# A change to a kernel

A Trainium2 kernel in Tile. Each change is traced through the code before it is run; then its result is given, and at the end why.

## The inputs

From the reference program:

~~~python
D_MODEL = 1024
BATCH = 1
SEQ = 256
DEPTH = 1
CHUNK = 64
EPS = 1e-6
RWKV_HEAD = 64
RWKV_HEADS = 8
RWKV_WIDTH = RWKV_HEADS * RWKV_HEAD
DECAY_LORA = 64
ICLR_LORA = 64
GATE_LORA = 128
GN_EPS = 64e-5
MLSTM_HEADS = 4
MLSTM_DK = 64
MLSTM_DV = 128
MLSTM_QK = MLSTM_HEADS * MLSTM_DK
MLSTM_WIDTH = MLSTM_HEADS * MLSTM_DV
CONV_WIDTH = 4
GATE_SOFTCAP = 15.0
MIX_WIDTH = RWKV_WIDTH + MLSTM_WIDTH
RWKV_COLS = 3 * RWKV_WIDTH + DECAY_LORA + ICLR_LORA + GATE_LORA
MLSTM_COLS = 2 * MLSTM_QK + 2 * MLSTM_WIDTH + 2 * MLSTM_HEADS
IN_COLS = RWKV_COLS + MLSTM_COLS
N_GROUPS = 4
EXPERTS_PER_GROUP = 8
N_EXPERTS = N_GROUPS * EXPERTS_PER_GROUP
TOP_K = 2
D_EXPERT = 256
DEPTH_2 = 2
N_EVEN = (DEPTH_2 + 1) // 2
N_ODD = DEPTH_2 // 2
GLA_HEADS = 4
GLA_DK = 64
GLA_DV = 128
GLA_RANK = 16
GLA_TAU = 16.0
GLA_CHUNK = 64
GLA_QK = GLA_HEADS * GLA_DK
GLA_V = GLA_HEADS * GLA_DV
SWA_HEADS = 8
SWA_KV_HEADS = 2
SWA_HEAD_DIM = 64
SWA_GROUP = SWA_HEADS // SWA_KV_HEADS
WINDOW = 128
def setup_inputs(seed=0):
    out = dict(first_inputs(seed))
    for name, value in second_inputs(seed + 1).items():
        if name != "x":
            out[name + "_2"] = value
    return out
def setup_inputs(seed=0):
    import zlib
    import numpy as np
    out = dict(_drawn_inputs(seed))
    spreads = {}
    factors = {'ada_b': 4.535,
     'mix_norm_w': 8.0,
     'rwkv_w_up': 25.304,
     'rwkv_k_k': 200.0,
     'rwkv_k_a': 4.478,
     'rwkv_gn_w': 64.0,
     'rwkv_gn_b': 200.0,
     'mlstm_conv_b': 200.0,
     'mlstm_i_b': 64.0,
     'mlstm_hn_w': 64.0,
     'ffn_norm_w': 34.528,
     'moe_b_group': 64.0,
     'moe_b_router': 64.0,
     'final_norm_w': 2.718,
     'gla_b_gate_2': 8.0,
     'gla_norm_w_2': 23.933,
     'attn_sinks_2': 200.0,
     'rwkv_w0': 8.0,
     'mlstm_conv_w': 8.0,
     'mlstm_f_b': 8.0,
     'ada_b_2': 2.956,
     'rel_bias_2': 20.594,
     'pool_scale_2': 5.947}
    for name, (base, spread) in spreads.items():
        noise = np.random.default_rng([zlib.crc32(name.encode()), seed]).standard_normal(out[name].shape)
        drawn = base * np.exp(spread * noise) if base else spread * noise
        out[name] = __import__('jax').numpy.asarray(drawn.astype(out[name].dtype))
    for name, factor in factors.items():
        out[name] = (out[name] * factor).astype(out[name].dtype)
    return out
~~~

## The kernel

This version passes the check below. Parts that the changes do not touch are left out, as marked.

~~~python
from contextlib import ExitStack
import numpy as np
import concourse.bass as bass
import concourse.tile as tile
from concourse import mybir
from concourse._compat import with_exitstack
F32 = mybir.dt.float32
F32R = mybir.dt.float32r
BF16 = mybir.dt.bfloat16
U32 = mybir.dt.uint32
I32 = mybir.dt.int32
AF = mybir.ActivationFunctionType
ALU = mybir.AluOpType
AX = mybir.AxisListType
PSUM = bass.MemoryType.PSUM
T = 256
D = 1024
EPS = 1e-6
GN_EPS = 64e-5
DECAY = float(np.exp(-0.5))
NEG = -1e30
LEVELS = (16, 32)
NWSLOT = 8
NSPLIT = 3
LOAD = 2.91
NT4 = 28
CAP = 32
MOE_AHEAD = 12
ENDS = 3
FB, KO = 1, 1
FA, F1, KA = 1, 0, 1
G1 = 1
PA, PB, PF = (0, 1, 2), (), (6, 6)
BIG1, BIG2 = (), (0,)
XO = 1
W8 = 2
W9 = 0
XS = 1
LD = 1
W7 = 2
E4N, E5N, E6, EP, AH = 2, 0, 2, 1, 3
# ... lines 42 to 48 stand in the diff
R5 = 0
R6 = 0
E5 = 3
GM = -1
VC = 2
WA = 9
EX = 1
CAT = (0, 1)
REUSE = 28
W1 = 4
W2 = 2
W3 = 0
W4 = 0
HB = 0
LB = 0
E3 = 0
E4 = 0
W5 = 0
W6 = 0
N1 = 99
E1, E2 = 9, 4
BAND = 143
VEC_ROWS = [
    ("rwkv_mu", 14), ("rwkv_w0", 4), ("rwkv_a0", 4), ("rwkv_k_k", 4),
    ("rwkv_k_a", 4), ("rwkv_r_k", 4), ("rwkv_gn_w", 4), ("rwkv_gn_b", 4), ("mlstm_conv_w", 16),
    ("mlstm_conv_b", 4), ("mlstm_hn_w", 4),
    ("norm_w_2", 32), ("gla_b_gate_2", 2), ("gla_norm_w_2", 1), ("pool_scale_2", 8),
    ("final_norm_w", 8), ("final_norm_w_2", 8),
]
VEC_OFF = {}
_o = 0
for _n, _r in VEC_ROWS:
    VEC_OFF[_n] = _o
    _o += _r
assert _o <= 128
def shape_constants():
    parts = []
    off = {}
    def put(name, a):
        a = np.asarray(a, np.float32)
        full = np.zeros((128, a.shape[1]), np.float32)
        full[: a.shape[0]] = a
        off[name] = (sum(p.shape[1] for p in parts), a.shape[1])
        parts.append(full)
    i = np.arange(128)
    j64 = np.arange(64)
    put("ident", np.eye(128))
    same = (i[:, None] // 64 == i[None, :] // 64).astype(np.float32)
    put("hsel", (i[:, None] // 64 == np.arange(2)[None, :]).astype(np.float32))
    put("late", np.zeros((128, 0)))
    rst = np.ones((128, T), np.float32)
    rst[:, ::64] = 0.0
    put("reset64", rst)
    put("negmask", np.where(i[:, None] <= np.arange(T)[None, :], 0.0, NEG))
    put("triu", (i[:, None] <= i[None, :]).astype(np.float32))
    put("striu", (i[:, None] < i[None, :]).astype(np.float32))
    put("iota32", np.broadcast_to(np.arange(32), (128, 32)))
    put("slots", np.broadcast_to(np.where(np.arange(32) < CAP, np.arange(32), -7), (128, 32)))
    put("quarter", (i[:, None] // 32 == np.arange(4)[None, :]).astype(np.float32))
    dist = np.arange(128)
    big = 16 + (np.log(np.maximum(dist, 1) / 16.0) / np.log(8.0) * 16).astype(np.int32)
    bucket = np.where(dist < 16, dist, np.minimum(big, 31))
    put("ident_rev", np.eye(128)[::-1])
    put("first", np.zeros((128, 0)))
    put("bd", same)
    put("bdc", np.eye(128) - same / 64.0)
    s = (i % 64)[:, None]
    t = j64[None, :]
    strict = (t > s).astype(np.float32)
    incl = (t >= s).astype(np.float32)
    put("mask_si", np.concatenate([strict, incl], 1))
    put("eye64", (t == s).astype(np.float32))
    low = np.arange(16)[None, :] > np.arange(16)[:, None]
    put("neg_low16", np.broadcast_to(-low.astype(np.float32).reshape(1, 256), (128, 256)))
    for l in LEVELS:
        put(f"lev{l}", ((s // (2 * l) == t // (2 * l)) & (s // l < t // l)).astype(np.float32))
    put("buckets", (np.arange(32)[:, None] == bucket[None, :]).astype(np.float32))
    put("gla_mask", incl)
    put("pool", np.zeros((128, 0)))
    for w in (2, 4, 8, 16):
        t = np.arange(BAND)[None, :]
        d = t - i[:, None]
        win = ((d >= 0) & (d < w)).astype(np.float32)
        put(f"band{w}", win / np.float32(w) - (d == 0))
        t = t[:, :16]
        put(f"head{w}", win[:, :16] / np.minimum(t + 1, w).astype(np.float32) - (d[:, :16] == 0))
    return np.concatenate(parts, 1), off
CONST, COFF = shape_constants()
NEARLY, NLATE, NCONST = (COFF[n][0] for n in ("late", "first", "pool"))
class Net:
    def __init__(self, ctx, tc, I, const, out, dbg=None):
        self.tc, self.nc, self.I, self.out = tc, tc.nc, I, out
        self.dbg = dbg or {}
        self.cpool = ctx.enter_context(tc.tile_pool(name="const", bufs=1))
        self.wpool = ctx.enter_context(tc.tile_pool(name="wslots", bufs=NWSLOT))
        self.spool = ctx.enter_context(tc.tile_pool(name="wsplit", bufs=NSPLIT))
        self.tpool = ctx.enter_context(tc.tile_pool(name="work", bufs=NT4))
        self.mpool = ctx.enter_context(tc.tile_pool(name="misc", bufs=2))
# ... lines 147 to 153 stand in the diff
        self.vectors = N1
    def mm(self, out, lhsT, rhs, **kw):
        n = 1
        for d in out.shape[1:]:
            n *= d
        self.now += max(n * (4 if rhs.dtype == F32 else 1) / 2400.0, 0.055) * self.mm_scale
        return self.nc.tensor.matmul(out, lhsT, rhs, **kw)
    def later(self, name, gen, lane=0):
        self.lanes[lane].append((name, gen))
    def step(self, lane):
        name, gen = self.lanes[lane][0]
        if next(gen, None) is None:
            self.done.add(name)
            self.lanes[lane].pop(0)
    def mark(self, s):
        if "marks" in self.dbg:
            self.dbg["marks"].append((round(self.now, 1), round(self.loaded, 1), s))
    def arrival(self):
        n = len(self.freed) - NWSLOT
        return max(self.loaded, self.freed[n] if n >= 0 else 0.0) + LOAD
    def fill(self, gap):
        end = self.now + gap
        self.side_step()
        n = 0
        while self.now < end:
# ... lines 179 to 184 stand in the diff
                self.turns += 1
            elif loaded:
                self.step(1)
                self.vectors -= 1
                self.turns = 0
            else:
                break
        self.now = max(self.now, end)
    def side_step(self):
        if self.side and next(self.side, None) is None:
            self.side = None
    def warm(self, n, after=None):
        if n:
            p = self.ps("pwarm")
            if after is not None:
                self.mm(p[0:after.shape[1], 0:1], after, self.ones[:, 0:1], start=True, stop=True)
            for _ in range(n):
                self.nc.tensor.matmul(p.rearrange("p (k n) -> p k n", k=4), self.ident_r,
                                      self.ident_r[:, None, :].to_broadcast([128, 4, 128]), start=True, stop=True)
    def more(self, n):
        for _ in range(n):
            if self.lanes[1]:
# ... lines 207 to 213 stand in the diff
        st = ExitStack()
        for i in ins:
            st.enter_context(self.tc.issue_after(getattr(i, "ins", i)))
        return st
    def dump(self, name, t, idx=None):
        if name in self.dbg:
            d = self.dbg[name]
            self.nc.gpsimd.dma_start(d if idx is None else d[idx], t)
    def dump_x(self, name):
        for a in range(2):
            self.dump(name, self.x[a], (slice(None), a))
    def c(self, name):
        o, n = COFF[name]
        return self.cs[:, o:o + n] if o < NLATE else self.first[:, o - NLATE:o - NLATE + n]
    res, half_ins, big = {}, {}, False
    def ps(self, name, tag="mm"):
        return self.psum.tile([128, 512], F32, name=name, tag=tag, bufs={"mm": 7, "ada": 1}[tag])
    def t4(self, name, dt=F32):
        return self.tpool.tile([128, 1024], dt, name=name, tag="t4")
    def t1(self, name, n=256, dt=F32, bufs=2):
        return self.mpool.tile([128, n], dt, name=name, tag=f"t{n}", bufs=bufs)
    def vec(self, name, j=0):
        o = VEC_OFF[name] + j
        return self.vcol[:, o:o + 1]
    def slot(self):
        self.loaded = self.arrival()
        self.freed.append(self.loaded)
        return self.wpool.tile([128, 2048], F32, name="w", tag="w")
    def used(self, waits=True):
        self.freed[-1] = max(self.now, self.loaded + 2.0)
        if waits:
            self.now = self.freed[-1]
    def split(self, w, perm=None):
        nc = self.nc
        h, l = (self.t4(n, F32R) if self.big else self.spool.tile([128, 1024], F32R, name=n, tag=n) for n in ("wh", "wl"))
        if perm is None:
            nc.scalar.copy(h, w)
            self.split_ins = nc.vector.tensor_sub(l, w, h)
        else:
            (src, dst), n = perm, 1024 // 512
            for i in range(n):
                s = slice(i * 512, (i + 1) * 512)
                nc.scalar.copy(dst(h[:, s]), src(w[:, s]))
                nc.vector.tensor_sub(dst(l[:, s]), src(w[:, s]), dst(h[:, s]))
        return h, l
    def setup(self):
        nc, I = self.nc, self.I
        cp = self.cpool
        ccol = cp.tile([128, 2, 8], F32, name="ccol")
        nc.scalar.dma_start(ccol[:, 0], I["c"].rearrange("o (p j) -> p (o j)", j=8))
        nc.scalar.dma_start(ccol[:, 1], I["c_2"].rearrange("o (p j) -> p (o j)", j=8))
        self.x = [self.t4("x") for _ in range(2)]
        for a in range(2):
            nc.scalar.dma_start(self.x[a], I["x"][0, a * 128:(a + 1) * 128])
        self.cs = cp.tile([128, NLATE], F32, name="cs")
        nc.scalar.dma_start(self.cs[:, :NEARLY], self.const_ap[:, :NEARLY])
        bias_rows = self.t4("bias_rows")
        self.bias_rows = bias_rows[0:36, 0:512]
        nc.scalar.dma_start(self.bias_rows[0:12, :], I["ada_b"].rearrange("o (r q) -> (o r) q", q=512))
        nc.scalar.dma_start(self.bias_rows[12:36, :], I["ada_b_2"].rearrange("l s (r q) -> (l s r) q", q=512))
        p = self.ps("pbias")
        for q in range(4):
            nc.tensor.transpose(p[:, q * 36:(q + 1) * 36], self.bias_rows[:, q * 128:(q + 1) * 128],
                                self.c("ident")[0:36, 0:36])
        self.ident_r = cp.tile([128, 128], F32R, name="ident_r")
        nc.vector.tensor_copy(self.ident_r, self.c("ident"))
        self.biasT = cp.tile([128, 4, 36], F32, name="biasT")
        nc.vector.tensor_copy(self.biasT, p[:, 0:144].rearrange("p (q r) -> p q r", q=4))
        self.mixw = bias_rows[0:8, 640:768]
        nc.scalar.dma_start(self.mixw, I["mix_norm_w"].rearrange("o (r q) -> (o r) q", q=128))
        self.fnr = bias_rows[0:8, 768:896]
        nc.scalar.dma_start(self.fnr, I["ffn_norm_w"].rearrange("o (r q) -> (o r) q", q=128))
        vr = self.vr = bias_rows[:, 512:640]
        nc.vector.memset(vr[64:128, :], 0.0)
        one = cp.tile([128, 1], F32, name="one")
        nc.vector.memset(one, 1.0)
        self.ones = one.to_broadcast([128, 128])
        self.mhalf = cp.tile([128, 1], F32, name="mhalf")
        nc.vector.memset(self.mhalf, -0.5)
        sg = cp.tile([128, 2, 8], F32, name="csg")
# ... lines 294 to 299 left out
        nc, I = self.nc, self.I
# ... lines 301 to 378 left out
    def ada_load(self, srcs, k):
        n = 2048 // len(srcs)
        w = self.slot()
        for i, ap in enumerate(srcs):
            self.nc.sync.dma_start(w[:, i * n:(i + 1) * n], ap.rearrange("(p j) n -> j p n", j=8)[k])
        self.small_loads()
        return w
    def ada_steps(self, which, srcs, rows, name, out, rowwise=False):
        nc = self.nc
        acc = self.ps("pada", "ada")
        for k in range(8):
            w = self.ada_load(srcs, k)
            for j in range(4):
                nc.tensor.matmul(acc[32 * j:32 * j + 32, :], self.csil[:, which, k:k + 1].to_broadcast([128, 32]),
                                 w[:, j * 512:(j + 1) * 512], start=(k == 0), stop=(k == 7))
            self.used()
            self.now += 1.0
            if k < 7:
                yield 2.9
        self.ada_cols(acc, rows, name, out, rowwise)
        yield 2.9
    def ada_half(self, half, m):
        nc = self.nc
        acc = self.ps("pada", "ada")
        src = self.I["ada_w"][0][:, 0:2048].rearrange("(p j) (s h n) -> h p j s n", j=8, s=2, h=2)[half]
        W = []
        for k in range(0, 8, 2):
            w = self.slot().rearrange("p (j s n) -> p j s n", j=2, s=2)
            for j in range(2):
                nc.sync.dma_start(w[:, j], src[:, k + j])
            if half == 0:
                self.small_loads()
            W.append(w)
        yield
        for k, v in zip(range(0, 8, 2), W):
            for j in range(2):
                for s in range(2):
                    r = 64 * s + 32 * j
                    nc.tensor.matmul(acc[r:r + 32, :], self.csil[:, 0, k + j:k + j + 1].to_broadcast([128, 32]),
                                     v[:, j, s], start=(k == 0), stop=(k == 6))
            yield
        t = self.t4("adas")
        s = t[:, 0:512]
        nc.vector.tensor_copy(s, acc)
        p = self.ps("padt")
        for q in range(4):
            nc.tensor.transpose(p[:, q * 128:(q + 1) * 128], s[:, q * 128:(q + 1) * 128], self.c("ident"))
        mh = m.rearrange("p (i h q) -> p h q i", i=2, h=2)[:, half]
        nc.vector.tensor_add(mh, p.rearrange("p (q r) -> p q r", r=128)[:, :, 0:128:64], self.biasT[:, :, half:4:2])
        nc.vector.tensor_add(mh, mh, p.rearrange("p (q r) -> p q r", r=128)[:, :, 32:128:64])
    def ada_cols(self, p, rows, name, out, rowwise=False):
        nc = self.nc
        t = self.t4("adas")
        s = t[:, 0:512]
        nc.vector.tensor_copy(s, p)
        m = out["m"] = self.cpool.tile([128, 16], F32, name=name)
        p = self.ps("padt")
        for q in range(4):
            nc.tensor.transpose(p[:, q * 128:(q + 1) * 128], s[:, q * 128:(q + 1) * 128], self.c("ident"))
        for i, r0 in enumerate(rows):
            nc.vector.tensor_add(m[:, 8 * i:8 * i + 8].rearrange("p (j q) -> p q j", q=4),
                                 p.rearrange("p (q r) -> p q r", r=128)[:, :, 64 * i:64 * i + 64:32],
                                 self.biasT[:, :, r0:r0 + 2])
        if rowwise:
            m = out["rows"] = self.cpool.tile([128, 16], F32, name=name + "r")
            for b in range(2):
                p = self.ps("padt")
                for i in range(4):
                    nc.tensor.transpose(p[0:64, i * 128:(i + 1) * 128], s[:, 4 * b + i:512:8], self.c("ident"))
                pv = p.rearrange("p (i r) -> p i r", r=128)
                for j in range(4):
                    o, q = (j // 2) * 8 + 4 * b, slice(64 * (j % 2), 64 * (j % 2) + 64)
                    nc.vector.tensor_copy(m[q, o:o + 4], pv[0:64, :, 32 * j])
            nc.vector.tensor_add(m, m, self.bias8.rearrange("p s j -> p (s j)"))
    def vector_sum(self, which, srcs):
        nc = self.nc
        acc = None
        for k in range(8):
            w = self.ada_load(srcs, k)
            acc = w if acc is None else acc
            self.used(False)
            ck = self.csil[:, which, k:k + 1]
            for h in range(VC):
                s = slice(h * 2048 // VC, (h + 1) * 2048 // VC)
                if k == 0:
                    nc.vector.tensor_scalar(acc[:, s], w[:, s], ck, None, op0=ALU.mult)
                else:
                    nc.vector.scalar_tensor_tensor(acc[:, s], w[:, s], ck, acc[:, s], op0=ALU.mult, op1=ALU.add)
            yield 2.9
        p = self.ps("pada", "ada")
        for j in range(4):
            self.mm(p[32 * j:32 * j + 32, :], self.ones[:, 0:32], acc[:, j * 512:(j + 1) * 512], start=True, stop=True)
        return p
    def ada_vector(self, which, srcs, rows, name, out):
        p = yield from self.vector_sum(which, srcs)
        self.ada_cols(p, rows, name, out)
    def gate_rows(self, l, out):
        nc, I = self.nc, self.I
        p = yield from self.vector_sum(1, [I["ada_w_2"][l, s][:, 2048:3072] for s in range(2)])
        t = self.t4("grow")
        s, f = t[:, 0:512], t[:, 512:1024]
        for j in range(4):
            nc.gpsimd.dma_start(s[32 * j:32 * j + 32],
                              I["ada_b_2"][l, j // 2:j // 2 + 1, 2048 + 512 * (j % 2):2560 + 512 * (j % 2)].to_broadcast([32, 512]))
        nc.vector.tensor_add(s, s, p)
        if l == 1:
            for j in range(2):
                nc.gpsimd.dma_start(f[32 * j:32 * j + 32], I["pool_scale_2"][:, 512 * j:512 * j + 512].to_broadcast([32, 512]))
            nc.vector.tensor_mul(s[0:64], s[0:64], f[0:64])
        d = out["d"] = self.dpool.tile([4, 512], F32, name=f"gate_d{l}")
        for j in range(4):
            nc.gpsimd.dma_start(d[j:j + 1], s[32 * j:32 * j + 1])
    def gate_load(self, d, half, name):
        g = self.t4(name)
        for j in range(2):
            r = 2 * half + j
            self.nc.sync.dma_start(g[:, j * 512:(j + 1) * 512], d[r:r + 1].to_broadcast([128, 512]))
        return g
    def rows_of(self, m, name):
        g = self.t4(name)
        for i in range(2):
            p = self.ps("pgate")
            for j in range(4):
                o = 4 * i + j
                self.mm(p[:, j * 128:(j + 1) * 128], m[:, o:o + 1].to_broadcast([128, 128]), self.c("ident"),
                        start=True, stop=True)
            self.nc.scalar.copy(g[:, i * 512:(i + 1) * 512], p)
        return g
    def ada_gate(self, m, half, name):
        return self.rows_of(m[:, 8 * half:8 * half + 8], name)
    def vecs(self, name, n=8):
        return self.vcol[:, VEC_OFF[name]:VEC_OFF[name] + n]
    def combine(self, m, wname, w0, name):
        sc = self.cpool.tile([128, 8], F32, name=name)
        o = VEC_OFF[wname] + w0
        self.nc.vector.scalar_tensor_tensor(sc, m[:, 8:16], 1.0, self.vcol[:, o:o + 8], op0=ALU.add, op1=ALU.mult)
        return sc
    def ss(self):
        return self.mpool.tile([128, 3, 2], F32, name="ss", tag="ss")
    def squares(self, ss, a, c, x, junk=None, first=True):
        if junk is None:
            junk = self.t4("junk")[:, :x.shape[1]]
        self.sq_ins = self.nc.scalar.activation(junk, x, AF.Square, accum_out=ss[:, c, a:a + 1])
        if c == 0 and first:
            self.first_half(ss[:, 0, a:a + 1])
    def first_half(self, v):
        self.nc.vector.tensor_scalar(v, v, 1.0 / D, EPS, op0=ALU.mult, op1=ALU.add)
    def add_mean(self, ss, a, c, v):
        self.nc.vector.scalar_tensor_tensor(v, ss[:, c, a:a + 1], 1.0 / D, ss[:, 0, a:a + 1], op0=ALU.mult, op1=ALU.add)
    def rstd(self, ss, a):
        v = self.mpool.tile([128, 1], F32, name="msq", tag="msq")
        self.add_mean(ss, a, 1, v)
        r = self.mpool.tile([128, 1], F32, name="rstd", tag="rstd", bufs=4)
        self.rsqrt(r, v)
        self.msq = v
        return r
    def normed(self, ss):
        xn = [self.t4("xn") for _ in range(2)]
        for a in range(2):
            r = self.rstd(ss, a)
            n = 512 if a and XS else 1024
            i = self.nc.vector.tensor_scalar(xn[a][:, 0:n], self.x[a][:, 0:n], r, None, op0=ALU.mult)
            if n < 1024:
                j = self.nc.scalar.activation(xn[a][:, n:], self.x[a][:, n:], AF.Copy, scale=r)
                self.norm_ins = [i, j]
            else:
                self.norm_ins = [i, self.sq_ins]
        return xn
    def turn(self, xn, parts=1):
        banks = [self.ps("ptr") for _ in range(4)]
        n = 8 // parts
        for i in range(2 * parts):
            a = i % 2
# ... lines 552 to 624 left out
    def ahead(self, n=1):
        while len(self.pieces) < n and self.jobs:
            p = next(self.jobs[0], None)
# ... lines 628 to 641 left out
        for _ in range(n // 128):
# ... lines 643 to 672 left out
        for _ in gen:
# ... lines 674 to 693 left out
    def rwkv_prep(self, lora, kg, S):
# ... lines 695 to 704 left out
        for _ in range(2):
            next(kg)
# ... lines 707 to 792 left out
    def rwkv_core(self, S):
# ... lines 794 to 876 left out
        for j in range(1, 15):
# ... lines 878 to 883 left out
            if j % 5 == 4:
                next(chore, None)
# ... lines 886 to 906 left out
        for cp in range(2):
# ... lines 908 to 913 left out
            next(chore, None)
# ... lines 915 to 921 left out
        for li, lev in enumerate(LEVELS):
# ... lines 923 to 928 left out
            next(chore, None)
            for cp in range(2):
# ... lines 931 to 936 left out
                next(chore, None)
                self.fill(0.35)
        for _ in chore:
            pass
        vt, bk, kk = t512["v"], t512["bt"], t512["kt"]
        W = []
# ... lines 943 to 1012 left out
        p = [self.ps("py") for _ in range(2)]
# ... lines 1014 to 1132 left out
    def mlstm_core(self, S):
        nc = self.nc
        m = lambda n, w=8: self.mpool.tile([128, 2, w], F32, name=n, tag=n, bufs=1)
        while "mg" not in self.done:
# ... lines 1137 to 1163 left out
        at = m("ga", 4)
# ... lines 1165 to 1184 left out
        while not {"mqk", "mv"} <= self.done:
# ... lines 1186 to 1254 left out
        if self.gate is not None and a not in self.res:
# ... lines 1256 to 1302 left out
        nc, I = self.nc, self.I
# ... lines 1304 to 1326 left out
    def route(self, ss, scale, shift):
# ... lines 1328 to 1422 left out
        for _ in range(NWSLOT - 4):
            next(self.expert_loads)
# ... lines 1425 to 1477 left out
        nc, tc, I = self.nc, self.tc, self.I
# ... lines 1479 to 1542 left out
    def moe_loads(self):
        nc, I = self.nc, self.I
        self.moe_w = {}
        self.moe_free = {"w": NWSLOT, "t4": MOE_AHEAD - NSPLIT, "split": NSPLIT}
        for n, (kind, e) in enumerate(self.moe_order()):
            first = n < 4 + MOE_AHEAD
            order = ("w",) if WA <= n < WA + 4 else ("t4", "split") if first else ("w", "t4", "split") if n < REUSE else ("w",)
            while True:
                pool = next((o for o in order if self.moe_free[o]), None)
# ... lines 1552 to 1556 left out
            W = I["moe_w_" + kind][0, e]
# ... lines 1558 to 1581 left out
        w, _ = self.moe_w[kind, e]
        return w[half]
    def moe_done(self, *keys):
        for k in keys:
            self.moe_free[self.moe_w.pop(k)[1]] += 1
        while any(self.moe_free.values()):
            if next(self.expert_loads, self) is self:
# ... lines 1589 to 1591 left out
    def moe(self, S, consts):
# ... lines 1593 to 1645 left out
        for g in range(8):
# ... lines 1647 to 1649 left out
            with self.behind(quad(g, 0, "gate", p)):
# ... lines 1651 to 1655 left out
                if g == 7:
                    next(consts)
# ... lines 1658 to 1686 left out
        nc, I = self.nc, self.I
# ... lines 1688 to 1727 left out
    def attn_first(self, *ins):
        W = self.I["attn_w_in_2"][0]
# ... lines 1730 to 1737 left out
    def attn_in(self, H, S):
        nc, I = self.nc, self.I
        W = I["attn_w_in_2"][0]
# ... lines 1741 to 1809 left out
        self.later("gqk", self.chan_steps(512, H, qk))
        self.later("gv", values())
        self.later("gg", gate())
# ... lines 1813 to 1817 left out
        at = self.t4("gat")
# ... lines 1819 to 1953 left out
        live = {}
# ... lines 1955 to 1980 left out
    def mlp(self, H, ss, last, then=lambda: None):
# ... lines 1982 to 1984 left out
        for g in range(9):
# ... lines 1986 to 1998 left out
            for _ in range(4):
                if self.lanes[1] and g > 0:
                    with self.behind(self.mod_ins):
                        self.step(1)
# ... lines 2003 to 2030 left out
                        self.mm(o, ph[:, ts], h[:, cs], start=(q == 1 and i == 0), stop=False, skip_group_check=q is not None)
                        self.mm(o, ph[:, ts], l[:, cs], start=False, stop=False, skip_group_check=q is not None)
                        self.mm(o, pl[:, ts], h[:, cs], start=False, stop=(i == ENDS - 1), skip_group_check=q is not None)
                    self.add_gated(o, a, c, ss, q)
    def pool_load(self):
        I = self.I
        n = CONST.shape[1] - NCONST
        self.band = self.t4("band")[:, 0:n]
        self.nc.sync.dma_start(self.band, self.const_ap[:, NCONST:])
        w = self.pool_w = self.slot()
        self.nc.sync.dma_start(w.rearrange("p (g k n) -> p g k n", g=4, k=2),
                               I["pool_w_2"][0].rearrange("g (k p) n -> p g k n", p=128))
    def pool_mixer(self, xn, scale, ss):
        nc = self.nc
        w = self.pool_w
        WS = self.pool_parts
        with self.behind(*self.norm_ins):
            self.early(E6)
            if not WS:
                WS = [self.split(w[:, s * 1024:(s + 1) * 1024]) for s in range(2)]
        banks = {}
        hh, hl = [self.t4("hh", F32R) for _ in range(2)], [self.t4("hl", F32R) for _ in range(2)]
        cst = lambda n: self.band[:, COFF[n][0] - NCONST:COFF[n][0] - NCONST + COFF[n][1]]
        wins = {}
        def pooled(gi, a):
            win = (2, 4, 8, 16)[gi]
            band, head = cst(f"band{win}"), cst(f"head{win}")
            p = wins[gi] = self.ps("pwin") if a == 0 else wins[gi]
            for i in range(2):
                c = slice((2 * gi + i) * 128, (2 * gi + i + 1) * 128)
                o = p[:, i * T:(i + 1) * T]
                if a == 0:
                    self.mm(o[:, 0:16], xn[0][:, c], head, start=(i == 0), stop=True, skip_group_check=True)
                    self.mm(o[:, 16:BAND], xn[0][:, c], band[:, 16:], start=False, stop=False, skip_group_check=True)
                else:
                    self.mm(o[:, 128:T], xn[1][:, c], band[:, 0:128], start=False, stop=True, skip_group_check=True)
            if a == 0:
                return
            for i in range(2):
                k = 2 * gi + i
                s = slice((k % 4) * T, (k % 4 + 1) * T)
                nc.scalar.activation(hh[k // 4][:, s], p[:, i * T:(i + 1) * T], AF.Copy, scale=scale[:, k:k + 1])
                nc.vector.scalar_tensor_tensor(hl[k // 4][:, s], p[:, i * T:(i + 1) * T], scale[:, k:k + 1],
                                               hh[k // 4][:, s], op0=ALU.mult, op1=ALU.subtract)
        def product(gi, a):
            c = gi // 2
            if gi % 2 == 0:
                banks[c, a] = self.ps("ppl")
            for kc in range(2):
                o = (gi % 2 * 2 + kc) * 256
                h, l = (t[:, o:o + 256] for t in WS[c])
                ts = slice(o + a * 128, o + a * 128 + 128)
                ob = banks[c, a][:, (gi % 2) * 256:(gi % 2 + 1) * 256]
                self.mm(ob, hh[c][:, ts], h, start=(kc == 0 and gi % 2 == 0), stop=False, skip_group_check=True)
                self.mm(ob, hh[c][:, ts], l, start=False, stop=False, skip_group_check=True)
                self.mm(ob, hl[c][:, ts], h, start=False, stop=(kc == 1), skip_group_check=True)
            if gi % 2:
                self.add_gated(banks[c, a], a, c, ss)
        for gi in range(4):
            pooled(gi, 0)
        for gi in range(6):
            if gi < 4:
                pooled(gi, 1)
            if gi > 1:
                product(gi - 2, 0)
        for gi in range(4):
            product(gi, 1)
    def ada1(self, a, b, name, out, rowwise=False):
        W = self.I["ada_w"][0]
        srcs = [W[:, 1024 * a:1024 * a + 1024], W[:, 1024 * b:1024 * b + 1024]] if b != a + 1 else \
            [W[:, 1024 * a:1024 * a + 2048]]
        def steps():
            yield from self.ada_steps(0, srcs, [2 * a, 2 * b], name, out, rowwise)
            if rowwise:
                self.route_weights(out["m"])
                yield 1.0
        self.later(name, steps(), lane=1)
    def ada2(self, l, s, name, out):
        W = self.I["ada_w_2"][l, s]
        r = 12 + 6 * (2 * l + s)
# ... lines 2111 to 2121 stand in the diff
        self.setup()
        m = self.cpool.tile([128, 16], F32, name="ada_m")
        gen = self.ada_half(0, m)
        self.setup_rest()
        next(gen), next(gen)
        ss = self.ss()
        for a in range(2):
            for c in range(2):
                self.squares(ss, a, c, self.x[a][:, c * 512:(c + 1) * 512])
        xt = self.turn(self.normed(ss))
        self.all(gen)
        W = I["w_in"][0]
        for half in range(2):
            for c0, n in ((1536, 256), (512, 512)):
                self.cols(W, c0, n, kcs=range(4 * half, 4 * half + 4))
        for c0, n in ((0, 512), (1024, 512), (1792, 512), (2304, 512), (2816, 512)):
            self.cols(W, c0, n)
        self.ahead(1)
        p = self.ps("pvec")
        nc.tensor.transpose(p[:, 0:8], self.mixw, self.c("ident")[0:8, 0:8])
        mw = self.cpool.tile([128, 8], F32, name="mix_w")
        nc.vector.tensor_copy(mw, p[:, 0:8])
        sc = self.cpool.tile([128, 8], F32, name="sc_m")
        H, S = [], {}
        def modulate(half):
            o = slice(4 * half, 4 * half + 4)
            nc.vector.scalar_tensor_tensor(sc[:, o], m[:, 8:16][:, o], 1.0, mw[:, o], op0=ALU.add, op1=ALU.mult)
            H.extend(self.modulate(xt[2 * half:2 * half + 2], sc[:, o], m[:, o], F1))
        modulate(0)
        self.warm(9)
        gen = self.ada_half(1, m)
        lora, k = self.mixer_steps("lora", 256, 12, H, S), self.mixer_steps("k", 512, 4, H, S)
        for _ in range(4):
            next(lora)
        next(gen)
        for _ in range(2):
            next(k)
        self.all(gen)
        modulate(1)
        self.warm(9)
        for _ in range(2):
            next(k)
        self.setup_vectors()
        M = {}
        self.later("mg", self.mlstm_gates(H, M))
        self.later("r", self.mixer_steps("r", 512, 0, H, S))
        self.later("v", self.mixer_steps("v", 512, 8, H, S))
        self.later("mqk", self.mlstm_qk(H, M))
        self.later("mv", self.mlstm_v(H, M))
        self.later("mo", self.mlstm_o(H, M))
        self.ada1(2, 5, "g1", A["g1"])
        self.ada1(3, 4, "f", A["f"], rowwise=True)
        self.ada2(0, 0, "ada00", A["00"])
        self.ada2_gates(0, "gates20", A["g20"])
        self.ada2(0, 1, "ada01", A["01"])
        self.mark("H")
        self.side = self.mlstm_core(M)
        self.rwkv_prep(lora, k, S)
        self.mark("prep")
        print("CORE", self.now, self.arrival(), [n for l in self.lanes for n,_ in l])
        Y = self.rwkv_core(S)
        print("ENDCORE", self.now, self.arrival(), [n for l in self.lanes for n,_ in l], self.side)
        self.mark("core")
        self.vectors = 99
        self.expert_loads = self.moe_loads()
        consts = self.attn_consts()
        def experts(n):
            for _ in range(n):
                next(self.expert_loads)
        S["gate"]()
        experts(E1)
        next(consts)
        while self.side:
            self.fill(0)
        self.dump("ym", M["out"])
        HH, banks = [None, M["parts"]], {}
        self.later("pom", self.out_proj_half(I["w_out"][0], HH, 1, banks, True))
        yr = self.rwkv_out(S, Y)
        self.dump("yr", yr)
        self.mark("out")
# ... lines 2202 to 2204 left out
        next(consts)
# ... lines 2206 to 2214 left out
        print("DONE", sorted(self.done), [n for l in self.lanes for n,_ in l], self.now, self.arrival())
# ... lines 2216 to 2247 left out
        next(consts)
        self.warm(W2, sx[:, 1])
        self.need("ada00")
# ... lines 2251 to 2270 left out
        self.later("po", self.out_proj_half(I["attn_w_out_2"][0], HH, 1, banks, True))
# ... lines 2272 to 2287 left out
        self.later("gates21", self.gate_rows(1, A["g21"]), lane=1)
# ... lines 2289 to 2349 left out
~~~

## The check

Each version is built for the chip and then run in the instruction-level simulator with its race detector on. The run must end, and the outputs must be finite and agree with the reference within bounds. A version can fail by a data race, a semaphore race, a deadlock, NaN or inf, wrong values, a read of memory that it has not written, or a refusal by the build. The simulator fills memory that was never written with NaN and refuses most reads of bytes that still belong to an earlier tile. Tile gives a tile its slot at its first write; tiles of one tag take their slots in the order in which the code first writes them, while other ready work may be reordered; a deadlock over slots is found when the kernel is built. The race detector takes semaphore waits and drains, with what follows from them, as order. Queue order serves between TensorE's matmuls and transposes, except in the row-tile case below; on another engine it does not order a compute instruction's write after an earlier compute instruction's read, whatever the distance. It also counts as data races, when nothing orders them, two engines on one PSUM bank and 32-partition quadrant, reads included; two matmuls from different row tiles of one tiling mode into one bank and quadrant; and two Pool instructions in which different Q7 cores both read or both write the same 16 partitions, the cores being counted from each operand's start partition. A wait on an engine's compute instruction covers its earlier compute instructions. Most reads of SBUF or PSUM bytes last written under another tensor's name are refused, padding included.

## Change 1, to the kernel above

~~~diff
--- before.py
+++ after.py
@@ -42,7 +42,7 @@
 SM, SO = 1, 1
 PM, PO = "ada", "mm"
 R1 = 0
-RATIO = 3
+RATIO = 2
 R2 = 4
 R3 = 8
 R4 = 3
@@ -147,7 +147,7 @@
         self.psum = ctx.enter_context(tc.tile_pool(name="psum", bufs=1, space=PSUM))
         self.dpool = ctx.enter_context(tc.tile_pool(name="scratch", bufs=1, space=bass.MemoryType.DRAM))
         self.const_ap = const
-        self.lanes, self.done = [[], []], set()
+        self.lanes, self.done = [[], [], []], set()
         self.now, self.loaded, self.freed, self.mm_scale = 0.0, 0.0, [], 1.0
         self.jobs, self.pieces, self.small = [], [], []
         self.urgent, self.turns, self.side = ("mg", "r"), 0, None
@@ -179,6 +179,8 @@
             n += 1
             if n % 3 == 0:
                 self.side_step()
+            if self.lanes[2] and not (self.lanes[0] and self.lanes[0][0][0] in self.urgent) and self.arrival() + 2.0 <= self.now:
+                self.step(2)
             loaded = self.lanes[1] and self.vectors > 0 and self.arrival() + 2.0 <= self.now
             if self.lanes[0] and not (loaded and self.turns >= RATIO and self.lanes[0][0][0] not in self.urgent):
                 self.step(0)
@@ -207,7 +209,7 @@
                 self.step(1)
     def need(self, *names):
         for n in names:
-            lane = next((i for i in range(2) if any(m == n for m, _ in self.lanes[i])), None)
+            lane = next((i for i in range(3) if any(m == n for m, _ in self.lanes[i])), None)
             while n not in self.done:
                 self.step(lane)
     def behind(self, *ins):
@@ -2111,11 +2113,11 @@
         def steps():
             yield from (self.ada_vector if (l, s) != (0, 1) else self.ada_steps)(1, [W[:, 0:2048]], [r, r + 2], name, out)
             out["sc"] = self.combine(out["m"], "norm_w_2", (2 * l + s) * 8, name + "s")
-        self.later(name, steps(), lane=1)
+        self.later(name, steps(), lane=2 if name == "ada00" else 1)
     def ada2_gates(self, l, name, out):
         r = 12 + 12 * l + 4
         srcs = [self.I["ada_w_2"][l, s][:, 2048:3072] for s in range(2)]
-        self.later(name, self.ada_vector(1, srcs, [r, r + 6], name, out), lane=1)
+        self.later(name, self.ada_vector(1, srcs, [r, r + 6], name, out), lane=2)
     def run(self):
         nc, I = self.nc, self.I
         A = {n: {} for n in ("m", "g1", "f", "00", "g20", "01", "10", "g21", "11")}
~~~

### Trace

1. The diff, hunk by hunk:
- `RATIO` 3 to 2: a lane 1 step may come after two lane 0 steps.
- `self.lanes` gets a third list.
- `fill` gains a lane 2 step, taken ahead of the lane 1 test: `w` slots, VectorE, later PSUM tag `ada` and tag `t4`.
- `need` searches three lanes.
- `ada2` sends `ada00` to lane 2, and `ada2_gates` sends `gates20` there. Lane 1 keeps `g1`, `f`, `ada01`.

2. Python indices. `step(2)` uses `self.lanes[lane][0]` behind `if self.lanes[2]`, and the urgent test reads `self.lanes[0][0][0]` only when lane 0 is non-empty. Names are unique across lanes, so `range(3)` finds them. This closes. Whether a left-out line calls `need("gates20")`, which no longer precedes `ada01`, is not visible.

3. Can `fill` loop for ever? A trip with lane 0 empty and `loaded` false reaches `break`. Each lane 2 load raises `self.loaded` by at least `LOAD` = 2.91, so `arrival() + 2.0 <= self.now` turns false. This closes.

4. `w` slots. `vector_sum` keeps `acc` from trip k=0 until its last matmuls: one of 8 slots. At k=1 to 7 each new `w` is read by `scalar_tensor_tensor` and released. Lane 1's `ada_steps` holds each `w` only for its four matmuls. One pinned slot leaves seven circulating. By itself this closes; step 6 asks what `acc` waits for.

5. Data in `acc`. k=0 writes `acc[:, s]` from itself times `ck`, after the DMA wrote all 2048 columns; later trips add in place. Tile tracks these dependencies, and interleaving another generator touches another tile. No stale read arises.

6. PSUM tag `ada`. `ps` gives it `bufs` 1. `ada_steps` does `acc = self.ps("pada", "ada")`, writes it with `start=(k == 0)` at its first step and `stop=(k == 7)` at its eighth, and yields between. `vector_sum` writes its own `pada` only after its eighth load, on the ninth step. Formerly `g1`, `f`, `ada00`, `gates20` and `ada01` ran in series in lane 1, so one generator finished with the bank before the next took it. Now the ninth lane 2 step can fall while `g1` or `f` is, say, at k=3.

7. Does reordering resolve that case? Call lane 1's bank tile P1 and lane 2's P2. P2's first write waits for P1's release. P1 needs its k=4 to 7 matmuls, which could be moved ahead if their `w` loads arrive. Then P1 needs its reader in `ada_cols`: `t = self.t4("adas")`, `nc.vector.tensor_copy(s, p)`. Lane 2 wrote its own `adas` earlier in code order, also through `ada_cols`. Tiles of tag `t4` are first written in code order, so lane 1's `adas` comes after lane 2's. Lane 2's `adas` is written from P2. The loop is P2 → release of P1 → copy into lane 1's `adas` → first write of lane 2's `adas` → P2. The 28 `t4` slots do not break it, because the order of first writes is what binds.

8. A second blockage has the same shape: lane 2's `padt` is a tag `mm` tile waiting on its `adas`, so later `mm` tiles queue behind it, and so do the splits and `w` slots of lane 0.

9. Is the interleaving reached? In one `fill` trip lane 2 is stepped first; `arrival()` then grows by 2.91 or more, and `loaded` is tested for lane 1. Both step when `now` leads the old arrival by about 4.91 or more. While the urgent `mg` and `r` head lane 0, neither auxiliary lane moves in `fill`, so `now` can gain such a lead. Lane 2 needs 9 steps for `ada00` and about as many for `gates20`, so there are two completions, each of which must miss the open span of `g1`, `f` and `ada01`. An open span covers eight of about nine steps.

10. The counter-case: if `now` stays close to arrival, lane 2 takes every chance and lane 1 starts only after both vector generators end. Then P2 precedes P1 and nothing crosses. The values of `now` at the `fill` calls depend on left-out lines in `rwkv_prep` and `rwkv_core`, so this cannot be excluded.

11. Races and values. If the bank is taken in sequence, Tile orders PE writes and DVE reads within it, and each `pada` starts with `start=True`, so nothing accumulates on old sums. No numeric change follows.

12. Weighing: the single `ada` bank is now shared by two lanes with no guard, and an overlap closes a slot cycle through the `t4` order, found at build. Overlap looks more likely than complete starvation of lane 1. The forecast is a deadlock; a pass would rest on lane 2 finishing while lane 1 has no open accumulation.

Verdict before the run: it deadlocks (chance of passing: 33 in 100).

### Result

The version deadlocked.

~~~text
DeadlockException: Deadlock detected!
Tile pada_1211 (needed by I-1212, InstMatmult from kernel.py::160) is waiting for a slot of tag 'ada' of pool 'psum' (bufs=1); all of that tag's slots are held by pada_802.
Tile wh_1920 (needed by I-1922, InstTensorCopy from kernel.py::252) is waiting for a slot of tag 'wh' (without tag= or offset=, a tile's tag is its name) of pool 'wsplit' (bufs=3); all of that tag's slots are held by wh_1562, wh_1797, wh_1858.
Tile w_2257 (needed by I-2258, InstDMACopy from kernel.py::620) is waiting for a slot of tag 'w' (without tag= or offset=, a tile's tag is its name) of pool 'wslots' (bufs=8); all of that tag's slots are held by w_1275, w_1856, w_1903, w_1970, w_1976, w_2047, w_2197, w_798.
If the tiles on a line above must be live at the same time, raise bufs= for their tag or give some of them another tag.
  line 2348, in kernel: with tile.TileContext(nc) as tc:
~~~

## Trying a fix

Steps 6 and 7 found it: `pada_1211`, written through `self.mm` (line 160) in `vector_sum`, waits for `pada_802`, the open accumulation in `ada_steps`; `wh_1920` and `w_2257` likely queue behind. The repair must separate those banks; `ada_vector` already takes an `mm` bank for `padt` there.

~~~diff
--- before.py
+++ after.py
@@ -453,5 +453,5 @@
                     nc.vector.tensor_copy(m[q, o:o + 4], pv[0:64, :, 32 * j])
             nc.vector.tensor_add(m, m, self.bias8.rearrange("p s j -> p (s j)"))
-    def vector_sum(self, which, srcs):
+    def vector_sum(self, which, srcs, tag="ada"):
         nc = self.nc
         acc = None
@@ -468,10 +468,10 @@
                     nc.vector.scalar_tensor_tensor(acc[:, s], w[:, s], ck, acc[:, s], op0=ALU.mult, op1=ALU.add)
             yield 2.9
-        p = self.ps("pada", "ada")
+        p = self.ps("pada", tag)
         for j in range(4):
             self.mm(p[32 * j:32 * j + 32, :], self.ones[:, 0:32], acc[:, j * 512:(j + 1) * 512], start=True, stop=True)
         return p
     def ada_vector(self, which, srcs, rows, name, out):
-        p = yield from self.vector_sum(which, srcs)
+        p = yield from self.vector_sum(which, srcs, "mm")
         self.ada_cols(p, rows, name, out)
     def gate_rows(self, l, out):
~~~

With `ada_vector` on tag `mm`, lane 2 no longer waits for the `ada` bank. Its sum is read by the copy into `adas` before `padt` is first written, so the two need only one of 7 `mm` banks at once. `gate_rows` keeps `ada`, in series within lane 1. The remaining risks are a left-out user of tag `ada` and the `w` slot pinned by `gates20` when expert loads start. A pass is likely. Chance of passing: 80 in 100.

The patched version passed the check.

The run confirms that the patched version builds and passes; it was not run on a chip. The patch cures the fault for the check and keeps all three lanes with their interleaving. It adds no guard and gives up no part of the change; each `ada_vector` sum now takes its turn among the first writes of tag `mm`. The forecast's two risks, a left-out user of tag `ada` and the slot pinned by `gates20`, were guesses at left-out lines; the pass shows only that neither blocks this build.

## Why change 1 failed

The rule is that a one-slot tag must not be wanted by one generator while another, suspended at a `yield`, still holds its tile, if the later code that frees it must itself wait for the first generator's tile or for what queues behind it. It comes from `bufs` 1 for `ada` and from first writes of one tag keeping code order. Before the change, `g1`, `f`, `ada00`, `gates20` and `ada01` ran in series in lane 1, which kept their uses of the bank apart.

On a chip. The build stops while the instructions are being ordered, so no program exists and nothing reaches a chip.

The trace in hindsight. Step 6 decided it, and the overlap it describes did occur. Step 9's condition for both lanes to step is incomplete: while lane 0 is not empty, a lane 1 step in `fill` also needs `self.turns >= RATIO`, and it always needs `self.vectors > 0`. Step 4 counted one pinned `acc`; `w_1275` is likely a second, perhaps that of `gates20`. Step 7's loop through `adas` follows from the stated order, but the message prints `wh` and `w` waits, nearer to step 8. The patched version leaves the `t4` order as it was and moves every `ada_vector` sum to tag `mm`, which removes lane 2's wait for the `ada` bank; its pass fits both steps and does not tell them apart. Steps 9 and 10 rested on left-out `fill` calls.

To carry over. When a change moves generators from one serial lane to another lane, list each one-slot tag that a generator holds across a `yield`, and check whether the other lane asks for it before the holder's last read, and whether that read then queues behind the waiting tile.
